# A change to a kernel

A Trainium2 kernel in raw Bass. Each change is traced through the code before it is run; then its result is given, and at the end why.

## The inputs

From the reference program:

~~~python
D_MODEL = 1024
BATCH = 1
SEQ = 1024
DEPTH = 1
DEC_BATCH = 1
DEC_SEQ = 256
PAST_LEN = 128
F32 = jnp.float32
HEAD_DIM = 64
MIX_WIDTH = D_MODEL
N_HEADS_A = MIX_WIDTH // (2 * HEAD_DIM)
WIDTH_A = N_HEADS_A * HEAD_DIM
N_HEADS_B = MIX_WIDTH // (2 * HEAD_DIM)
N_KV_B = N_HEADS_B // 4
WIDTH_B = N_HEADS_B * HEAD_DIM
KV_WIDTH_B = N_KV_B * HEAD_DIM
IN_COLS = 3 * WIDTH_A + WIDTH_B + 2 * KV_WIDTH_B
SPLITS = (WIDTH_A, 2 * WIDTH_A, 3 * WIDTH_A, 3 * WIDTH_A + WIDTH_B, 3 * WIDTH_A + WIDTH_B + KV_WIDTH_B)
DILATED_PATTERNS = ((128, 1), (512, 4), (2048, 16))
ROPE_THETA = 500000.0
ROPE_DIMS_A = HEAD_DIM // 4
AXIAL_THETA = 10000.0
GRID_W = 64
Q_BLOCK = 128
N_GROUPS = 4
EXPERTS_PER_GROUP = 8
N_EXPERTS = N_GROUPS * EXPERTS_PER_GROUP
TOP_K_IN_GROUP = 2
D_EXPERT = D_MODEL // 2
MOE_BLOCK = 128
EPS = 1e-6
NEG = -1e30
kernel_name = 'hybrid_dilated_axial_hmoe_encoder'
_drawn_inputs = setup_inputs
def setup_inputs(seed: int = 0) -> dict:
    key = jax.random.key(seed)
    ks = jax.random.split(key, 26)
    D = D_MODEL
    nrm = jax.random.normal
    return {
        'x_prompt': nrm(ks[0], (BATCH, SEQ, D), F32),
        'x_sample': nrm(ks[1], (DEC_BATCH, DEC_SEQ, D), F32),
        'c_prompt': nrm(ks[2], (BATCH, D), F32),
        'c_sample': nrm(ks[3], (DEC_BATCH, D), F32),
        'ln1_g': 1.0 + 0.05 * nrm(ks[4], (DEPTH, D), F32),
        'ln2_g': 1.0 + 0.05 * nrm(ks[5], (DEPTH, D), F32),
        'w_ada': 0.5 * D ** -0.5 * nrm(ks[6], (DEPTH, D, 6 * D), F32),
        'b_ada': 0.02 * nrm(ks[7], (DEPTH, 6 * D), F32),
        'w_in': D ** -0.5 * nrm(ks[8], (DEPTH, D, IN_COLS), F32),
        'w_out': MIX_WIDTH ** -0.5 * nrm(ks[9], (DEPTH, MIX_WIDTH, D), F32),
        'qn_g': 1.0 + 0.05 * nrm(ks[10], (DEPTH, HEAD_DIM), F32),
        'kn_g': 1.0 + 0.05 * nrm(ks[11], (DEPTH, HEAD_DIM), F32),
        'on_a_g': 1.0 + 0.05 * nrm(ks[12], (DEPTH, WIDTH_A), F32),
        'on_b_g': 1.0 + 0.05 * nrm(ks[13], (DEPTH, WIDTH_B), F32),
        'w_rg': D ** -0.5 * nrm(ks[14], (DEPTH, D, N_GROUPS), F32),
        'b_rg': 0.01 * nrm(ks[15], (DEPTH, N_GROUPS), F32),
        'w_re': D ** -0.5 * nrm(ks[16], (DEPTH, D, N_EXPERTS), F32),
        'b_re': 0.01 * nrm(ks[17], (DEPTH, N_EXPERTS), F32),
        'w1': D ** -0.5 * nrm(ks[18], (DEPTH, N_EXPERTS, D, D_EXPERT), F32),
        'w3': D ** -0.5 * nrm(ks[19], (DEPTH, N_EXPERTS, D, D_EXPERT), F32),
        'w2': D_EXPERT ** -0.5 * nrm(ks[20], (DEPTH, N_EXPERTS, D_EXPERT, D), F32),
        'lnf_g': 1.0 + 0.05 * nrm(ks[21], (D,), F32),
        'w_adaf': 0.5 * D ** -0.5 * nrm(ks[22], (D, 2 * D), F32),
        'b_adaf': 0.02 * nrm(ks[23], (2 * D,), F32),
    }
def setup_inputs(seed=0):
    import zlib
    import numpy as np
    out = dict(_drawn_inputs(seed))
    spreads = {}
    factors = {'ln1_g': 4.974,
     'ln2_g': 3.299,
     'qn_g': 8.0,
     'kn_g': 8.0,
     'on_a_g': 4.43,
     'on_b_g': 4.625,
     'b_rg': 37.895,
     'b_re': 8.0}
    for name, (base, spread) in spreads.items():
        noise = np.random.default_rng([zlib.crc32(name.encode()), seed]).standard_normal(out[name].shape)
        drawn = base * np.exp(spread * noise) if base else spread * noise
        out[name] = jnp.asarray(drawn.astype(out[name].dtype))
    for name, factor in factors.items():
        out[name] = (out[name] * factor).astype(out[name].dtype)
    return out
~~~

## The kernel

This version passes the check below. Parts that the changes do not touch are left out, as marked.

~~~python
from contextlib import ExitStack
import numpy as np
import concourse.bass as bass
from concourse import mybir
F32 = mybir.dt.float32
F32R = mybir.dt.float32r
BF16 = mybir.dt.bfloat16
I32 = mybir.dt.int32
ALU = mybir.AluOpType
ACT = mybir.ActivationFunctionType
AX = mybir.AxisListType
P = 128
D = 1024
KC = D // P
S0, S1 = 1024, 256
T = S0 + S1
NT = T // P
NT0 = S0 // P
HD = 64
NHA = NHB = 8
NKVB = 2
NKH = NHA + NKVB
WA = NHA * HD
IN_COLS = 3 * WA + WA + 2 * NKVB * HD
EPS = 1e-6
NG, EPG, NE, FE = 4, 8, 32, 512
HALF = 512
SCALE = HD ** -0.5
VW = HD + 1
BW = HD + 2
VA = NHA * VW
WIN = 256
NOV = (2 * T) // P - 1
NBLK = NE + NOV
NRAW, NEXTRA = 12, 8
BLOCKS = [(0, 512), (512, 1024), (1024, 1536), (1536, 2048), (2048, 2304)]
class Steps:
    def __init__(self, eng, sem):
        self.eng, self.sem, self.base, self.n = eng, sem, 0, 0
# ... lines 40 to 44 left out
    def enter(self, i, per):
        self.kept, self.per = self.base + self.n, per
        self.base, self.n = i * per + self.kept, 0
    def leave(self, times):
        assert self.n == self.per, (self.n, self.per)
        self.base, self.n = self.kept + times * self.per, 0
class Memory:
    def __init__(self, nc, ctx, prefix):
        self.nc, self.ctx, self.prefix, self.owned = nc, ctx, prefix, []
        ctx.callback(self.release)
# ... lines 55 to 58 left out
    def sb(self, name, shape, dt=F32):
        return self.ctx.enter_context(self.nc.sbuf_tensor(f"{self.prefix}_{name}", shape, dt))
    def ps(self, name, shape=(P, 512), dt=F32):
        return self.ctx.enter_context(self.nc.psum_tensor(f"{self.prefix}_{name}", list(shape), dt))
    def sem(self, name):
        self.owned.append(self.nc.alloc_semaphore(f"{self.prefix}_{name}"))
        return self.owned[-1]
    def sems(self, name, n):
        return [self.sem(f"{name}{i}") for i in range(n)]
def make_identity(nc, eng, ident, sem):
    eng.memset(ident[:], 0.0).then_inc(sem, 1)
# ... lines 70 to 148 stand in the diff
                act.copy(w_hi[:, k, half * WHALF:(half + 1) * WHALF], wraw[:, n % NW, :]).then_inc(hi_ready, 1)
# ... lines 150 to 250 stand in the diff
                    sp.wait_ge(h_ready, t + 1)
# ... lines 252 to 277 stand in the diff
            pool.memset(eps[:], EPS)
            pool.memset(values[:], 1.0)
            make_identity(nc, pool, ident, const_made)
            def rstd_of(t, b):
                pool.wait_ge(ss_ready, t + 1)
                pool.tensor_tensor(ms[:, b:b + 1], ss[:, b:b + 1], eps[:, 0:1], ALU.add).then_inc(ms_ready, 1)
                pool.wait_ge(ms_ready, t + 1)
                pool.tensor_tensor(rstd[:, b:b + 1], ms[:, b:b + 1], neghalf[:, 0:1], ALU.pow).then_inc(rstd_ready, 1)
            rstd_of(0, 0)
            def body(t, b, u, s_next, last):
                if not last:
                    rstd_of(t + 1, 1 - b)
                for j in range(2):
                    w = (8, NKVB)[j]
                    pool.wait_ge(reduced, 2 * t + j + 1)
                    pool.tensor_tensor(ms8[:, 0:w], ss8[:, 0:w], eps[:, 0:w], ALU.add).then_inc(ms8_ready, 1)
                    pool.wait_ge(ms8_ready, 2 * t + j + 1)
                    pool.tensor_tensor(rs8[:, 0:w], ms8[:, 0:w], neghalf[:, 0:w], ALU.pow).then_inc(rs8_ready, 1)
            tiles(pool, body)
        @block.scalar
        def _(act):
            def square(t, b, u):
                act.wait_ge(x_loaded[b], (u + 1) * 16)
                if not isinstance(t, int) or t:
                    act.wait_ge(tp_ready, t)
                act.activation(h[:], x[:, b, :], ACT.Square, scale=D ** -0.5, accum_out=ss[:, b:b + 1]).then_inc(ss_ready, 1)
            def split_hi(t, b):
                act.wait_ge(tp_ready, t + 1)
                act.copy(hT_hi[:, b].rearrange("p k t -> p (k t)")[:, 0:HALF], tp[:, 0:HALF])
                act.copy(hT_hi[:, b].rearrange("p k t -> p (k t)")[:, HALF:D], tp[:, HALF:D]).then_inc(hi_ready, 1)
            square(0, 0, 0)
            split_hi(0, 0)
            def body(t, b, u, s_next, last):
                if not last:
                    square(t + 1, 1 - b, u + b)
                for n in order(last):
                    lo, hi = BLOCKS[n]
                    act.wait_ge(proj_ready[n], t + 1)
                    act.wait_ge(stored[n], (t + 1) * (16 if n < 4 else 32))
# ... lines 317 to 323 stand in the diff
                        act.activation(sq[:, 0:w], pp[n][:, 0:w], ACT.Square, scale=HD ** -0.5).then_inc(squared[n], 1)
                    if n == 2 and not last:
                        split_hi(t + 1, 1 - b)
            for n in range(5):
                act.sem_inc(stored[n], 16 if n < 4 else 32)
            act.sem_inc(staged[4], 1)
            tiles(act, body)
        @block.vector
        def _(dve):
            own = Steps(dve, dve_own)
            def make_h(t, b, u, s):
                dve.wait_ge(rstd_ready, t + 1)
                dve.wait_ge(mods_loaded, 64 + 32 * s)
                dve.scalar_tensor_tensor(out=h[:], in0=x[:, b, :], scalar=rstd[:, b:b + 1], in1=a1[:], op0=ALU.mult,
                                         op1=ALU.mult).then_inc(h_mul, 1)
                dve.wait_ge(h_mul, t + 1)
                dve.tensor_tensor(h[:], h[:], sh1[:], ALU.add).then_inc(h_ready, 1)
            def split_lo(t, b):
                dve.wait_ge(hi_ready, t + 1)
# ... lines 343 to 349 stand in the diff
                dve.wait_ge(copied[n], t + 2)
                dve.wait_ge(staged[(4, 0)[n]], t + 1 + int(last and n == 0))
                dve.wait_ge(rope_loaded[b], (u + 1) * 16)
                dve.tensor_tensor(a, v[:, :, 0:16], cos, ALU.mult)
                dve.tensor_tensor(c[:, :, 0:8], v[:, :, 8:16], sin[:, :, 0:8], ALU.mult)
                own.did(dve.tensor_tensor(c[:, :, 8:16], v[:, :, 0:8], sin[:, :, 8:16], ALU.mult))
                own.wait()
                dve.tensor_tensor(v[:, :, 0:16], a, c, ALU.add).then_inc(staged[n], 1)
            def norm_b(t, b, u, n, last):
# ... lines 359 to 365 stand in the diff
                dve.wait_ge(rs8_ready, 2 * t + j + 1)
                dve.wait_ge(staged[3 if j else 4 if last else 1], t + 1)
                own.did(dve.tensor_tensor(v3, v3, rs8[:, 0:H].unsqueeze(2).to_broadcast([P, H, HD]), ALU.mult))
                own.wait()
                own.did(dve.tensor_tensor(v3, v3, gqk[:, j, :].unsqueeze(1).to_broadcast([P, H, HD]), ALU.mult))
                own.wait()
                cos = rope[:, b, 32:96].unsqueeze(1).to_broadcast([P, H, HD])
                sin = rope[:, b, 96:160].rearrange("p (a c d) -> p a c d", a=2, c=2)
                v5 = v.rearrange("p (h a c d) -> p h a c d", a=2, c=2, d=16)
                s5 = sq[:, 0:W].rearrange("p (h a c d) -> p h a c d", a=2, c=2, d=16)
                dve.tensor_tensor(t1[:, 0:W].rearrange("p (h d) -> p h d", d=HD), v3, cos, ALU.mult)
                for c in range(2):
                    step = dve.tensor_tensor(s5[:, :, :, c, :], v5[:, :, :, 1 - c, :],
                                             sin[:, :, c, :].unsqueeze(1).to_broadcast([P, H, 2, 16]), ALU.mult)
# ... lines 380 to 396 stand in the diff
                pe.wait_ge(h_ready, t + 1)
                if not isinstance(t, int) or t:
                    pe.wait_ge(hT_ready, t)
# ... lines 400 to 405 stand in the diff
                pe.sem_inc(bank_read[n], 1)
            def body(t, b, u, s_next, last):
                pe.wait_ge(hT_ready, t + 1)
                for n in order(last):
                    lo, hi = BLOCKS[n]
                    pe.wait_ge(bank_read[n], t + 1)
                    for k in range(KC):
                        for a, w in ((hT_hi, w_hi), (hT_hi, w_lo), (hT_lo, w_hi)):
                            mm = pe.matmul(pp[n][:, 0:hi - lo], a[:, b, k, :], w[:, k, lo:hi],
                                           start=(k == 0 and w is w_hi and a is hT_hi),
                                           stop=(k == KC - 1 and a is hT_lo))
# ... lines 417 to 422 stand in the diff
    HP, STEPS = NHA // 2, NT0 + 1
    LAST = NHA * STEPS
    PAD = 64
    KW = PAD + S0 + PAD + S1
    SAMPLE = PAD + S0 + PAD
    NGR = STEPS
    with ExitStack() as ctx:
# ... lines 430 to 449 left out
        q_loaded, k_loaded, stored = m.sems("q_loaded", HP), m.sems("k_loaded", HP), m.sems("stored", 2)
# ... lines 451 to 460 left out
        def _(sp):
            def load_heads(hp):
                cols = slice(hp * P, (hp + 1) * P)
# ... lines 464 to 503 left out
        def _(pool):
# ... lines 505 to 508 left out
            for h in range(NHA):
                cols = slice(h * HD, (h + 1) * HD)
# ... lines 511 to 530 left out
        def _(act):
            def split_hi(h):
                cols = slice(h * HD, (h + 1) * HD)
# ... lines 534 to 568 left out
            def keep_turned_b(i):
# ... lines 570 to 575 left out
                dst = kT_b if what == "k" else kL_b
# ... lines 577 to 661 left out
        def _(pe):
# ... lines 663 to 692 left out
            def scores(n):
# ... lines 694 to 699 left out
                for x in range(2):
                    if i == NT0:
                        rows, keys = slice(S0 + x * P, S0 + (x + 1) * P), slice(SAMPLE, SAMPLE + WIN)
                    elif x == 0:
                        rows, keys = slice(i * P, (i + 1) * P), slice(i * P, i * P + WIN)
                    else:
                        g, c = divmod(i, 4)
                        rows, keys = slice(g * 512 + c, (g + 1) * 512, 4), slice(PAD + c, PAD + S0, 4)
# ... lines 708 to 718 left out
            def values(n):
# ... lines 720 to 757 left out
def stage_grouped(nc, kT, kL, v2, parts0, qT0, ident_f, ident, fold, q_dram, branches, o_dram):
    near_dram, far_dram = branches
    G = NHB // NKVB
    UNITS = [(t, kv) for t in range(NT) for kv in range(NKVB)]
    STEPS = [(u, hh) for u, (t, _) in enumerate(UNITS) for hh in (range(G) if t < NT0 else (None,))]
    LAST, NU = len(STEPS), len(UNITS)
# ... lines 764 to 767 left out
    with ExitStack() as ctx:
# ... lines 769 to 788 left out
        tp_ready, hi_kept, lo_kept = m.sems("tp_ready", 2), m.sems("hi_kept", 2), m.sems("lo_kept", 2)
        q_loaded, stored, joined, parts_loaded = (m.sems("q_loaded", 2), m.sems("stored", 2), m.sems("joined", 2),
                                                  m.sems("parts_loaded", 2))
# ... lines 792 to 1107 left out
        w_hi, w_lo = m.sb("w_hi", [P, KC, D], F32R), m.sb("w_lo", [P, KC, D], F32R)
        wraw, o, x = ring[:, 0:KC, :], ring[:, KC:KC + 2, :], ring[:, KC + 2:KC + 4, :]
# ... lines 1110 to 1117 left out
        ident = m.sb("ident", [P, P])
# ... lines 1119 to 1128 left out
        raw_loaded, o_loaded, x_loaded = m.sems("raw_loaded", KC), m.sems("o_loaded", 2), m.sems("x_loaded", 2)
        yp_ready = m.sems("yp_ready", 2)
        block = ctx.enter_context(nc.Block())
        LOOPS = 3
        def tiles(eng, body):
            body(0, 0, 0, 0)
            with eng.Fori(0, LOOPS) as i:
                body(2 * i + 1, 1, i, 0)
                body(2 * i + 2, 0, i + 1, 0)
            for t in range(2 * LOOPS + 1, NT):
                body(t, t % 2, t // 2, int(t >= NT0))
# ... lines 1140 to 1146 left out
            def load_mods(s):
                for dst, v in ((g1, 2), (sh2, 3), (a2, 4)):
                    sp.dma_start(dst[:], mods[s, v, :].unsqueeze(0).to_broadcast([P, D])).then_inc(mods_loaded, 16)
# ... lines 1150 to 1161 left out
            def body(t, b, u, s):
                if not isinstance(t, int) or t + 2 < NT:
                    sp.wait_ge(x1_ready, t + 1)
                    sp.sem_inc(carried, 1)
                    load(t + 2, b)
                sp.wait_ge(h2_ready, t + 1)
                sp.dma_start(h2_dram[bass.ts(t, P), :], h2[:]).then_inc(h2_stored, 16)
                if isinstance(t, int) and t == NT0 - 1:
                    load_mods(1)
# ... lines 1171 to 1185 left out
            def body(t, b, u, s):
                pool.wait_ge(ss_ready, t + 1)
                pool.tensor_tensor(ms[:], ss[:], eps[:], ALU.add).then_inc(ms_ready, 1)
                pool.wait_ge(ms_ready, t + 1)
                pool.tensor_tensor(rstd[:], ms[:], neghalf[:], ALU.pow).then_inc(rstd_ready, 1)
# ... lines 1191 to 1209 left out
            def body(t, b, u, s):
                if not is_last(t):
                    split_hi(t + 1, 1 - b)
                if not isinstance(t, int) or t:
                    keep_h2T(t - 1)
                act.wait_ge(x1_ready, t + 1)
                act.sem_inc(carried, 1)
                act.activation(sq[:], x1[:, bass.ts(t, D)], ACT.Square, scale=D ** -0.5, accum_out=ss[:]).then_inc(ss_ready, 1)
# ... lines 1218 to 1226 left out
            def split_lo(t, b):
                dve.wait_ge(oT_hi_ready, t + 1)
                dve.tensor_tensor(oT_lo[:, b].rearrange("p k t -> p (k t)"), tp[:],
                                  oT_hi[:, b].rearrange("p k t -> p (k t)").bitcast(F32), ALU.subtract).then_inc(oT_ready, 1)
# ... lines 1231 to 1305 left out
def stage_route(nc, extra, extra_loaded, w2, w3, logits, gates, slots, tokens, overflow):
    NCH, CONSTS = 2, 12
# ... lines 1308 to 1328 left out
        before = m.sb("before", [P, NT + 1, NE], BF16)
# ... lines 1330 to 1334 left out
        slot = m.sb("slot", [P, NCH, NT])
        pp = m.ps("pp", (P, (NT + 1) * NE))
        tp = m.ps("tp")
        own_sem, consts, subbed, exped, d_ready, e_ready, sel_ready, pos_ready, places_ready, tokens_ready = (
            m.sem(n) for n in ("own", "consts", "subbed", "exped", "d_ready", "e_ready", "sel_ready", "pos_ready",
                               "places_ready", "tokens_ready"))
# ... lines 1341 to 1474 left out
def stage_experts(nc, raw, raw_loaded, extra, extra_loaded, tokens, h2_dram, w1, w3, w2, y_dram):
    FC = FE // P
    CH, NSPL = D, 6
    with ExitStack() as ctx:
        m = Memory(nc, ctx, "exp")
        w_hi, w_lo = m.sb("w_hi", [P, NSPL, CH], F32R), m.sb("w_lo", [P, NSPL, CH], F32R)
        rows = m.sb("rows", [P, 2], I32)
# ... lines 1482 to 1486 left out
        ident = m.sb("ident", [P, P])
        pa, pb, thp = m.ps("pa"), m.ps("pb"), m.ps("thp")
        py, txp = m.ps("py", (P, D)), m.ps("txp", (P, D))
# ... lines 1490 to 1493 left out
        x_loaded = m.sems("x_loaded", 2)
        block = ctx.enter_context(nc.Block())
        LOOPS = (NE - 6) // 2
        def experts(eng, body, tail=None):
# ... lines 1498 to 1563 left out
            def body(e, b, turn):
                if more(e, 2):
                    pool.wait_ge(tx_ready, e + 1)
                    pool.sem_inc(carried, 1)
                    gather(e + 2, b)
# ... lines 1569 to 1622 left out
        def _(dve):
            def split_lo(e, c):
                to, _ = place(e, c, NSPL)
                dve.wait_ge(hi_done, number(e, c) + 1)
                dve.tensor_tensor(w_lo[:, to, :], raw_at(e, c)[0], w_hi[:, to, :].bitcast(F32), ALU.subtract).then_inc(lo_done, 1)
# ... lines 1628 to 1642 left out
            def body(e, b, turn):
                for c in chunks(e):
                    split_lo(e, c)
                    if first(e) and c == 3:
                        split_xT(0, 0)
                    if c == 2 and not first(e):
                        gate_up(e - 1)
                    if c == 5:
                        split_hT(e - 1)
                    if c == 8 and more(e, 1):
                        split_xT(e + 1, 1 - b)
# ... lines 1654 to 1720 left out
def stage_overflow(nc, tokens, overflow, h2_dram, w1, w3, w2, y_dram):
    FC = FE // P
    with ExitStack() as ctx:
        m = Memory(nc, ctx, "ovf")
        w1_sb, w3_sb, w2_sb = m.sb("w1", [P, KC, FE]), m.sb("w3", [P, KC, FE]), m.sb("w2", [P, FC, D])
        rows = m.sb("rows", [P, 1], I32)
        xg, xT = m.sb("xg", [P, D]), m.sb("xT", [P, KC, P])
        u, hm, hT, y = m.sb("u", [P, FE]), m.sb("hm", [P, FE]), m.sb("hT", [P, FC, P]), m.sb("y", [P, D])
        ident = m.sb("ident", [P, P])
        pa, pb, thp = m.ps("pa"), m.ps("pb"), m.ps("thp")
        py, txp = m.ps("py", (P, D)), m.ps("txp", (P, D))
# ... lines 1732 to 1745 left out
            def body(j):
                sp.wait_ge(y_stored, 16 * (j + 1))
                sp.sem_inc(carried, 1)
                e = sp.value_load(overflow[0:1, bass.ds(j, 1)], min_val=0, max_val=NE - 1)
                for dst, w, k in ((w1_sb, w1, KC), (w3_sb, w3, KC), (w2_sb, w2, FC)):
                    sp.dma_start(dst[:].rearrange("p k n -> p (k n)"),
                                 w[bass.ds(e, 1)].rearrange("e (p k) n -> (e p) (k n)", k=k)).then_inc(w_loaded, 16)
                sp.wait_ge(y_kept, j + 1)
                sp.sem_inc(carried, 1)
                sp.dma_start(y_dram[bass.ts(NE + j, P), :], y[:]).then_inc(y_stored, 16)
                sp.wait_ge(y_stored, 16 * (j + 2))
                sp.sem_inc(carried, 1)
# ... lines 1758 to 1761 left out
            def body(j):
                pool.wait_ge(y_stored, 16 * (j + 1))
                pool.sem_inc(carried, 1)
                pool.tensor_copy(rows[:], tokens[:, bass.ds(NE + j, 1)]).then_inc(rows_ready, 1)
                pool.wait_ge(rows_ready, j + 1)
                pool.sem_inc(carried, 1)
                pool.indirect_dma_start(xg[:], None, h2_dram, bass.IndirectOffsetOnAxis(ap=rows[:], axis=0)
                                        ).then_inc(x_loaded, 16)
# ... lines 1770 to 1772 left out
            def body(j):
                act.wait_ge(ab_ready, 2 * j + 1)
                act.activation(u[:], pa[:], ACT.Silu).then_inc(silued, 1)
                act.wait_ge(y_ready, j + 1)
                act.copy(y[:], py[:]).then_inc(y_kept, 1)
# ... lines 1778 to 1780 left out
            def body(j):
                dve.wait_ge(tx_ready, j + 1)
                dve.tensor_copy(xT[:].rearrange("p k t -> p (k t)"), txp[:]).then_inc(xT_ready, 1)
                dve.wait_ge(ab_ready, 2 * j + 2)
                dve.wait_ge(silued, j + 1)
                dve.tensor_tensor(hm[:], u[:], pb[:], ALU.mult).then_inc(hm_ready, 1)
                dve.wait_ge(th_ready, j + 1)
                dve.tensor_copy(hT[:].rearrange("p k t -> p (k t)"), thp[:]).then_inc(hT_ready, 1)
# ... lines 1789 to 1814 left out
def stage_combine(nc, gates, slots, x1, y_dram, mods, out):
    NY, NM, AHEAD = 3, 3, 4
    with ExitStack() as ctx:
# ... lines 1818 to 1822 left out
        rows = m.sb("rows", [P, NT, 2], I32)
        ident, gate = m.sb("ident", [P, P]), m.sb("gate", [P, NT, 2, P])
        mix = [m.ps(f"mix{i}", (P, D)) for i in range(NM)]
        names = ("eps_made", "id_made", "rows_ready", "gate_ready", "mixed", "gated", "x2_ready", "ms_ready", "rstd_ready", "scaled", "res_ready")
        (eps_made, id_made, rows_ready, gate_ready, mixed, gated, x2_ready, ms_ready, rstd_ready, scaled, res_ready) = (m.sem(n) for n in names)
        y_loaded = m.sems("y_loaded", NT)
        stored, g2_loaded, last_loaded = m.sems("stored", 2), m.sems("g2_loaded", 2), m.sems("last_loaded", 2)
# ... lines 1830 to 1833 left out
        def _(sp):
            def load_mods(s, which):
                for dst, v in which:
                    sp.dma_start(dst[:, s, :], mods[s, v, :].unsqueeze(0).to_broadcast([P, D])).then_inc(
                        (g2_loaded if dst is g2 else last_loaded)[s], 16)
# ... lines 1839 to 1925 left out
def hybrid_encoder_kernel(nc, x_all, c_all, ln1_g, ln2_g, w_ada, b_ada, w_in, w_out, qn_g, kn_g, on_a_g, on_b_g,
                          w_rg, b_rg, w_re, b_re, w1, w3, w2, lnf_g, w_adaf, b_adaf, rope_tab, count_tab, out):
    def scratch(name, shape):
        return nc.dram_tensor(name, shape, F32, kind="Internal").ap()
    mods = scratch("mods", (2, 8, D))
    q, k, v = scratch("q", (T, WA + NHB * HD)), scratch("k", (T, NKH * HD)), scratch("v", (T, VA + NKVB * HD))
    branches = scratch("near", (T, NHA, BW)), scratch("far", (S0, NHA, BW))
    o, h2 = scratch("o", (T, D)), scratch("h2", (T, D))
    y = scratch("y", (NBLK * P, D))
# ... lines 1935 to 1942 stand in the diff
        partsB, qTB = m.sb("parts", [P, NHB, 2, HD], F32R), m.sb("qT", [P, NHB // NKVB, P], F32R)
        ident_f, ident, fold = m.sb("ident_f", [P, P]), m.sb("ident", [P, P], F32R), m.sb("fold", [P, HD])
        stage_dilated(nc, kT, kL, v2, partsB, qTB, ident_f, ident, fold, q, k, v, count_tab, branches, y)
        stage_grouped(nc, kT, kL, v2, partsB, qTB, ident_f, ident, fold, q, branches, o)
    with ExitStack() as ctx:
        m = Memory(nc, ctx, "route")
# ... lines 1949 to 1952 left out
        with ExitStack() as ring_ctx:
            ring = Memory(nc, ring_ctx, "ring")
            raw, raw_loaded = ring.sb("raw", [P, NRAW, D]), ring.sems("raw_loaded", NRAW)
# ... lines 1956 to 1976 left out
def count_table():
# ... lines 1978 to 1980 left out
    key, row = np.arange(WIN)[None, :], np.arange(P)[:, None]
# ... lines 1982 to 2009 left out
~~~

## The check

Each version is built for the chip and then run in the instruction-level simulator with its race detector on. The run must end, and the outputs must be finite and agree with the reference within bounds. A version can fail by a data race, a semaphore race, a deadlock, NaN or inf, wrong values, a read of memory that it has not written, or a refusal by the build. The simulator fills memory that was never written with NaN and refuses most reads of bytes that still belong to an earlier tile. The race detector takes semaphore waits and drains, with what follows from them, as order. Queue order serves between TensorE's matmuls and transposes, except in the row-tile case below; on another engine it does not order a compute instruction's write after an earlier compute instruction's read, whatever the distance. It also counts as data races, when nothing orders them, two engines on one PSUM bank and 32-partition quadrant, reads included; two matmuls from different row tiles of one tiling mode into one bank and quadrant; and two Pool instructions in which different Q7 cores both read or both write the same 16 partitions, the cores being counted from each operand's start partition. A wait on an engine's compute instruction covers its earlier compute instructions. Most reads of SBUF or PSUM bytes last written under another tensor's name are refused, padding included.

## Change 1, to the kernel above

~~~diff
--- before.py
+++ after.py
@@ -70,79 +70,64 @@
     eng.wait_ge(sem, 1)
     eng.affine_select(out=ident[:], in_=ident[:], compare_op=ALU.not_equal, fill=1.0, base=0,
                       pattern=[[-1, P]], channel_multiplier=1).then_inc(sem, 1)
-def stage_modulation(nc, w_hi, w_lo, c_all, w_ada, b_ada, w_adaf, b_adaf, ln1_g, ln2_g, lnf_g, w_in, mods):
-    NR, NW = 6, 2
+def stage_modulation(nc, w_hi, w_lo, cT, first, x_all, c_all, w_ada, b_ada, ln1_g, w_in, rope_tab, qn_g, kn_g, mods):
+    NR, NW = 3, 3
     WHALF = IN_COLS // 2
-    NC, NWC = 8 * KC, 2 * KC
-    vectors = [(w_ada, b_ada, v * D, {1: ln1_g, 4: ln2_g}.get(v)) for v in range(6)] + [
-        (w_adaf, b_adaf, 0, None), (w_adaf, b_adaf, D, lnf_g)]
-    scales = [v for v in range(8) if vectors[v][3] is not None]
+    NV, NC, NWC = 2, 2 * KC, 2 * KC
     with ExitStack() as ctx:
         m = Memory(nc, ctx, "mod")
         ring = m.sb("ring", [P, NR, D])
         wraw = m.sb("wraw", [P, NW, WHALF])
         c_sb = m.sb("c", [2, D])
-        cT = m.sb("cT", [P, KC, 2])
         ident = m.sb("ident", [2, 2])
-        bias, norm_w, row = m.sb("bias", [2, 2, D]), m.sb("norm_w", [2, D]), m.sb("row", [2, 2, D])
+        norm_w, row = m.sb("norm_w", [2, D]), m.sb("row", [2, NV, D])
         pc = m.ps("pc")
         pm = [m.ps(f"pm{i}", [2, D]) for i in range(2)]
         names = ("c_loaded", "silued", "id_made", "cT_ready", "cT_copied", "ring_used", "hi_ready", "lo_ready", "row_ready",
-                 "scaled", "norm_w_loaded")
+                 "scaled", "norm_w_loaded", "row_stored", "pad_made")
         (c_loaded, silued, id_made, cT_ready, cT_copied, ring_used, hi_ready, lo_ready, row_ready,
-         scaled, norm_w_loaded) = (m.sem(n) for n in names)
+         scaled, norm_w_loaded, row_stored, pad_made) = (m.sem(n) for n in names)
         ring_loaded, raw_loaded = m.sems("ring_loaded", NR), m.sems("raw_loaded", NW)
-        bias_loaded, row_stored = m.sems("bias_loaded", 2), m.sems("row_stored", 2)
+        bias_loaded = m.sems("bias_loaded", 2)
         block = ctx.enter_context(nc.Block())
         @block.sync
         def _(sp):
             sp.dma_start(c_sb[:], c_all).then_inc(c_loaded, 16)
-            def load_w_in(n):
+            for n in range(NC):
+                v, k = divmod(n, KC)
+                if n >= NR:
+                    sp.wait_ge(ring_used, n - NR + 1)
+                sp.dma_start(ring[:, n % NR, :], w_ada.rearrange("(p k) n -> p k n", k=KC)[:, k, v * D:(v + 1) * D]
+                             ).then_inc(ring_loaded[n % NR], 16)
+            for n in range(NWC):
                 k, half = divmod(n, 2)
                 if n >= NW:
                     sp.wait_ge(lo_ready, n - NW + 1)
                 sp.dma_start(wraw[:, n % NW, :], w_in.rearrange("(p k) n -> p k n", k=KC)[:, k, half * WHALF:(half + 1) * WHALF]
                              ).then_inc(raw_loaded[n % NW], 16)
-            for n in range(NC):
-                v, k = divmod(n, KC)
-                w, _, col, _ = vectors[v]
-                if n >= NR:
-                    sp.wait_ge(ring_used, n - NR + 1)
-                sp.dma_start(ring[:, n % NR, :], w.rearrange("(p k) n -> p k n", k=KC)[:, k, col:col + D]
-                             ).then_inc(ring_loaded[n % NR], 16)
-                if n % (NC // NWC) == 0:
-                    load_w_in(n // (NC // NWC))
+                if n == NW:
+                    first.load_tiles(sp, x_all, rope_tab, qn_g, kn_g)
+                if n == NWC - 3:
+                    sp.wait_ge(row_stored, 32)
+                    first.load_mods(sp, mods, 0)
         @block.gpsimd
         def _(pool):
-            def load_bias(v):
-                _, b, col, norm = vectors[v]
-                if v >= 2:
-                    pool.wait_ge(row_ready, v - 1)
-                pool.dma_start(bias[:, v % 2, :], b[col:col + D].unsqueeze(0).to_broadcast([2, D])).then_inc(bias_loaded[v % 2], 16)
-                if norm is not None:
-                    if scales.index(v):
-                        pool.wait_ge(scaled, scales.index(v))
-                    pool.dma_start(norm_w[:], norm[:].unsqueeze(0).to_broadcast([2, D])).then_inc(norm_w_loaded, 16)
-            load_bias(0)
-            load_bias(1)
+            for v in range(NV):
+                pool.dma_start(row[:, v, :], b_ada[v * D:(v + 1) * D].unsqueeze(0).to_broadcast([2, D])).then_inc(bias_loaded[v], 16)
+            pool.dma_start(norm_w[:], ln1_g[:].unsqueeze(0).to_broadcast([2, D])).then_inc(norm_w_loaded, 16)
             pool.memset(ident[:], 0.0).then_inc(id_made, 1)
             pool.wait_ge(id_made, 1)
             pool.affine_select(out=ident[:], in_=ident[:], compare_op=ALU.not_equal, fill=1.0, base=0,
                                pattern=[[-1, 2]], channel_multiplier=1).then_inc(id_made, 1)
-            for v in range(8):
-                if v in scales:
-                    pool.wait_ge(scaled, scales.index(v) + 1)
-                else:
-                    pool.wait_ge(row_ready, v + 1)
-                pool.dma_start(mods[:, v, :], row[:, v % 2, :]).then_inc(row_stored[v % 2], 16)
-                if v + 2 < 8:
-                    load_bias(v + 2)
-            for b in range(2):
-                pool.wait_ge(row_stored[b], 16 * 4)
+            pool.wait_ge(row_ready, 1)
+            pool.dma_start(mods[:, 0, :], row[:, 0, :]).then_inc(row_stored, 16)
+            pool.wait_ge(scaled, 1)
+            pool.dma_start(mods[:, 1, :], row[:, 1, :]).then_inc(row_stored, 16)
+            pool.wait_ge(row_stored, 32)
         @block.scalar
         def _(act):
             act.wait_ge(c_loaded, 16)
-            act.activation(row[:, 0, :], c_sb[:], ACT.Silu).then_inc(silued, 1)
+            act.activation(c_sb[:], c_sb[:], ACT.Silu).then_inc(silued, 1)
             for n in range(NWC):
                 k, half = divmod(n, 2)
                 act.wait_ge(raw_loaded[n % NW], 16 * (n // NW + 1))
@@ -150,101 +135,130 @@
         @block.vector
         def _(dve):
             dve.wait_ge(cT_ready, 1)
-            dve.tensor_copy(cT[:].rearrange("p k s -> p (k s)"), pc[:, 0:2 * KC]).then_inc(cT_copied, 1)
-            def split_lo(n):
+            dve.tensor_copy(cT[:, 0:2 * KC], pc[:, 0:2 * KC]).then_inc(cT_copied, 1)
+            for v in range(NV):
+                dve.wait_ge(ring_used, (v + 1) * KC)
+                dve.wait_ge(bias_loaded[v], 16)
+                dve.tensor_tensor(row[:, v, :], row[:, v, :], pm[v][:], ALU.add).then_inc(row_ready, 1)
+            dve.wait_ge(row_ready, 2)
+            dve.wait_ge(norm_w_loaded, 16)
+            dve.scalar_tensor_tensor(out=row[:, 1, :], in0=row[:, 1, :], scalar=1.0, in1=norm_w[:], op0=ALU.add, op1=ALU.mult
+                                     ).then_inc(scaled, 1)
+            for n in range(NWC):
                 k, half = divmod(n, 2)
                 cols = slice(half * WHALF, (half + 1) * WHALF)
                 dve.wait_ge(hi_ready, n + 1)
-                dve.tensor_tensor(w_lo[:, k, cols], wraw[:, n % NW, :], w_hi[:, k, cols].bitcast(F32),
-                                  ALU.subtract).then_inc(lo_ready, 1)
-            for v in range(8):
-                for n in range(v * NWC // 8, (v + 1) * NWC // 8):
-                    split_lo(n)
-                dve.wait_ge(ring_used, (v + 1) * KC)
-                dve.wait_ge(bias_loaded[v % 2], 16 * (v // 2 + 1))
-                if v >= 2:
-                    dve.wait_ge(row_stored[v % 2], 16 * (v // 2))
-                dve.tensor_tensor(row[:, v % 2, :], pm[v % 2][:], bias[:, v % 2, :], ALU.add).then_inc(row_ready, 1)
-                if v in scales:
-                    dve.wait_ge(row_ready, v + 1)
-                    dve.wait_ge(norm_w_loaded, 16 * (scales.index(v) + 1))
-                    dve.scalar_tensor_tensor(out=row[:, v % 2, :], in0=row[:, v % 2, :], scalar=1.0, in1=norm_w[:], op0=ALU.add,
-                                             op1=ALU.mult).then_inc(scaled, 1)
+                dve.tensor_tensor(w_lo[:, k, cols], wraw[:, n % NW, :], w_hi[:, k, cols].bitcast(F32), ALU.subtract).then_inc(lo_ready, 1)
         @block.tensor
         def _(pe):
             pe.wait_ge(silued, 1)
             pe.wait_ge(id_made, 2)
             for k in range(KC):
-                mm = pe.transpose(pc[:, 2 * k:2 * k + 2], row[:, 0, k:D:KC], ident[:])
+                mm = pe.transpose(pc[:, 2 * k:2 * k + 2], c_sb[:, k:D:KC], ident[:])
             mm.then_inc(cT_ready, 1)
             pe.wait_ge(cT_copied, 1)
             for n in range(NC):
                 v, k = divmod(n, KC)
                 pe.wait_ge(ring_loaded[n % NR], 16 * (n // NR + 1))
-                if v >= 2 and k == 0:
-                    pe.wait_ge(row_ready, v - 1)
                 for j in range(D // HALF):
-                    mm = pe.matmul(pm[v % 2][:, j * HALF:(j + 1) * HALF], cT[:, k, :], ring[:, n % NR, j * HALF:(j + 1) * HALF],
+                    mm = pe.matmul(pm[v][:, j * HALF:(j + 1) * HALF], cT[:, 2 * k:2 * k + 2], ring[:, n % NR, j * HALF:(j + 1) * HALF],
                                    start=(k == 0), stop=(k == KC - 1))
                 mm.then_inc(ring_used, 1)
-def stage_projection(nc, w_hi, w_lo, x_all, mods, rope_tab, qn_g, kn_g, q_dram, k_dram, v_dram):
+class First:
+    def __init__(self, m):
+        self.x, self.rope = m.sb("x", [P, 2, D]), m.sb("rope", [P, 2, 160])
+        self.a1, self.sh1, self.gqk = m.sb("a1", [P, D]), m.sb("sh1", [P, D]), m.sb("gqk", [P, 2, HD])
+        self.x_loaded, self.rope_loaded = m.sems("x_loaded", 2), m.sems("rope_loaded", 2)
+        self.mods_loaded = m.sem("mods_loaded")
+    def load_tiles(self, sp, x_all, rope_tab, qn_g, kn_g):
+        for t in range(2):
+            sp.dma_start(self.x[:, t, :], x_all[t * P:(t + 1) * P, :]).then_inc(self.x_loaded[t], 16)
+            sp.dma_start(self.rope[:, t, :], rope_tab[t * P:(t + 1) * P, :]).then_inc(self.rope_loaded[t], 16)
+        sp.dma_start(self.gqk[:, 0, :], qn_g[:].unsqueeze(0).to_broadcast([P, HD])).then_inc(self.mods_loaded, 16)
+        sp.dma_start(self.gqk[:, 1, :], kn_g[:].unsqueeze(0).to_broadcast([P, HD])).then_inc(self.mods_loaded, 16)
+    def load_mods(self, sp, mods, s):
+        sp.dma_start(self.sh1[:], mods[s, 0, :].unsqueeze(0).to_broadcast([P, D])).then_inc(self.mods_loaded, 16)
+        sp.dma_start(self.a1[:], mods[s, 1, :].unsqueeze(0).to_broadcast([P, D])).then_inc(self.mods_loaded, 16)
+def stage_projection(nc, w_hi, w_lo, cT, first, x_all, mods, rope_tab, w_ada, b_ada, w_adaf, b_adaf, ln2_g, lnf_g, q_dram, k_dram, v_dram):
+    CW, KS, NR, LAG = 256, 4, 2, 0
     with ExitStack() as ctx:
         m = Memory(nc, ctx, "prj")
-        x = m.sb("x", [P, 2, D])
-        rope = m.sb("rope", [P, 2, 160])
+        x, rope, a1, sh1, gqk = first.x, first.rope, first.a1, first.sh1, first.gqk
+        x_loaded, rope_loaded, mods_loaded = first.x_loaded, first.rope_loaded, first.mods_loaded
         h = m.sb("h", [P, D])
         hT_hi, hT_lo = m.sb("hT_hi", [P, 2, KC, P], F32R), m.sb("hT_lo", [P, 2, KC, P], F32R)
-        stage = m.sb("stage", [P, IN_COLS])
+        stage = m.sb("stage", [P, IN_COLS - WA])
         values = m.sb("values", [P, NHA, VW])
-        a1, sh1 = m.sb("a1", [P, D]), m.sb("sh1", [P, D])
         sq, t1 = m.sb("sq", [P, 512]), m.sb("t1", [P, 512])
         t1b = m.sb("t1b", [P, 128])
-        gqk = m.sb("gqk", [P, 2, HD])
         ident = m.sb("ident", [P, P])
         ss, ms, rstd = m.sb("ss", [P, 2]), m.sb("ms", [P, 2]), m.sb("rstd", [P, 2])
         ss8, ms8, rs8 = m.sb("ss8", [P, 8]), m.sb("ms8", [P, 8]), m.sb("rs8", [P, 8])
         neghalf, eps = m.sb("neghalf", [P, 8]), m.sb("eps", [P, 8])
         tp = m.ps("tp", (P, D))
         pp = [m.ps(f"pp{n}") for n in range(5)]
-        names = ("const_made", "mods_loaded", "ss_ready", "ms_ready", "rstd_ready", "h_mul", "h_ready", "tp_ready",
+        names = ("const_made", "ss_ready", "ms_ready", "rstd_ready", "h_mul", "h_ready", "tp_ready",
                  "hi_ready", "hT_ready", "reduced", "ms8_ready", "rs8_ready", "dve_own")
-        (const_made, mods_loaded, ss_ready, ms_ready, rstd_ready, h_mul, h_ready, tp_ready, hi_ready, hT_ready, reduced,
+        (const_made, ss_ready, ms_ready, rstd_ready, h_mul, h_ready, tp_ready, hi_ready, hT_ready, reduced,
          ms8_ready, rs8_ready, dve_own) = (m.sem(n) for n in names)
-        x_loaded, rope_loaded = m.sems("x_loaded", 2), m.sems("rope_loaded", 2)
         proj_ready, copied, squared = m.sems("proj_ready", 5), m.sems("copied", 5), m.sems("squared", 5)
         staged, stored = m.sems("staged", 5), m.sems("stored", 5)
         block = ctx.enter_context(nc.Block())
         bank_read = copied[:3] + squared[3:]
-        LOOPS, LAST = 3, NT - 1
-        def tiles(eng, body, steps=None, per=None):
-            with eng.Fori(0, LOOPS) as i:
-                if steps:
-                    steps.enter(i, per)
-                for b in range(2):
-                    body(2 * i + b, b, i, 0, False)
-                if steps:
-                    steps.leave(LOOPS)
-            for t in range(2 * LOOPS, NT):
+        LAST = NT - 1
+        PLACE = (slice(0, 512), slice(512, 1024), None, slice(1024, 1536), slice(1536, 1792))
+        vectors = [(w_ada, b_ada, v * D, {4: ln2_g}.get(v)) for v in range(2, 6)] + [(w_adaf, b_adaf, 0, None), (w_adaf, b_adaf, D, lnf_g)]
+        PARTS = [(v, part) for v in range(len(vectors)) for part in range(D // CW)]
+        SCALED = [i for i, (v, _) in enumerate(PARTS) if vectors[v][3] is not None]
+        NSLOT = len(PARTS) * KC // KS
+        ring = m.sb("ring", [P, NR, KS, CW])
+        row, norm_w = m.sb("row", [2, 2, CW]), m.sb("norm_w", [2, CW])
+        pm = m.ps("pm", (P, HALF))
+        ring_loaded, bias_loaded = m.sems("ring_loaded", NR), m.sems("bias_loaded", 2)
+        ring_used, row_ready, scaled, norm_w_loaded, row_stored = (
+            m.sem(n) for n in ("ring_used", "row_ready", "scaled", "norm_w_loaded", "row_stored"))
+        def tiles(eng, body):
+            for t in range(NT):
                 body(t, t % 2, t // 2, int(t + 1 >= NT0), t == LAST)
         def order(last):
             return (3, 4, 0, 1, 2) if last else (0, 1, 2, 3, 4)
-        stores = [(q_dram, 0, 0, 512), (k_dram, 0, 512, 1024), (v_dram, 0, 0, VA), (q_dram, 512, 1536, 2048)]
+        stores = [(q_dram, 0, WA), (k_dram, 0, WA), (v_dram, 0, VA), (q_dram, WA, WA)]
         @block.sync
         def _(sp):
             def load_x(t, b):
                 sp.dma_start(x[:, b, :], x_all[bass.ts(t, P), :]).then_inc(x_loaded[b], 16)
             def load_rope(t, b):
                 sp.dma_start(rope[:, b, :], rope_tab[bass.ts(t, P), :]).then_inc(rope_loaded[b], 16)
-            def load_mods(s):
-                sp.dma_start(sh1[:], mods[s, 0, :].unsqueeze(0).to_broadcast([P, D])).then_inc(mods_loaded, 16)
-                sp.dma_start(a1[:], mods[s, 1, :].unsqueeze(0).to_broadcast([P, D])).then_inc(mods_loaded, 16)
-            load_x(0, 0)
-            load_mods(0)
-            sp.dma_start(gqk[:, 0, :], qn_g[:].unsqueeze(0).to_broadcast([P, HD])).then_inc(mods_loaded, 16)
-            sp.dma_start(gqk[:, 1, :], kn_g[:].unsqueeze(0).to_broadcast([P, HD])).then_inc(mods_loaded, 16)
-            load_rope(0, 0)
-            load_x(1, 1)
-            load_rope(1, 1)
+            def load_ring(i):
+                part, c = divmod(i, KC // KS)
+                v, col = PARTS[part]
+                w, _, c0, _ = vectors[v]
+                if i >= NR:
+                    sp.wait_ge(ring_used, i - NR + 1)
+                sp.dma_start(ring[:, i % NR], w.rearrange("(p k) n -> p k n", k=KC)[:, c * KS:(c + 1) * KS, c0 + col * CW:c0 + (col + 1) * CW]
+                             ).then_inc(ring_loaded[i % NR], 16)
+            def load_bias(i):
+                v, part = PARTS[i]
+                _, b, c0, norm = vectors[v]
+                cols = slice(c0 + part * CW, c0 + (part + 1) * CW)
+                if i >= 2:
+                    sp.wait_ge(row_stored, 16 * (i - 1))
+                sp.dma_start(row[:, i % 2, :], b[cols].unsqueeze(0).to_broadcast([2, CW])).then_inc(bias_loaded[i % 2], 16)
+                if i in SCALED:
+                    if SCALED.index(i):
+                        sp.wait_ge(scaled, SCALED.index(i))
+                    sp.dma_start(norm_w[:], norm[part * CW:(part + 1) * CW].unsqueeze(0).to_broadcast([2, CW])).then_inc(norm_w_loaded, 16)
+            def store_row(i):
+                v, part = PARTS[i]
+                if i in SCALED:
+                    sp.wait_ge(scaled, SCALED.index(i) + 1)
+                else:
+                    sp.wait_ge(row_ready, i + 1)
+                sp.dma_start(mods[:, 2 + v, part * CW:(part + 1) * CW], row[:, i % 2, :]).then_inc(row_stored, 16)
+            for i in range(NR):
+                load_ring(i)
+            load_bias(0)
+            load_bias(1)
             def body(t, b, u, s_next, last):
                 peeled = isinstance(t, int)
                 if not peeled or t + 2 < NT:
@@ -252,26 +266,35 @@
                     load_x(t + 2, b)
                 if peeled and t == NT0 - 2:
                     sp.wait_ge(h_ready, NT0)
-                    load_mods(1)
+                    first.load_mods(sp, mods, 1)
                 for n in order(last):
+                    slot = 5 * t + order(last).index(n) + NR
+                    if slot < NSLOT:
+                        load_ring(slot)
+                    slot -= NR + LAG
+                    if slot >= 2 and slot % 2 == 0 and slot <= NSLOT:
+                        store_row(slot // 2 - 1)
+                    if slot >= 2 and slot % 2 == 1 and slot // 2 + 1 < len(PARTS):
+                        load_bias(slot // 2 + 1)
                     if n == 4:
                         sp.wait_ge(staged[4], t + 2)
-                        sp.dma_start(k_dram[bass.ts(t, P), WA:WA + 128], stage[:, 2048:2176]).then_inc(stored[4], 16)
-                        sp.dma_start(v_dram[bass.ts(t, P), VA:VA + 128], stage[:, 2176:2304]).then_inc(stored[4], 16)
+                        sp.dma_start(k_dram[bass.ts(t, P), WA:WA + 128], stage[:, 1536:1664]).then_inc(stored[4], 16)
+                        sp.dma_start(v_dram[bass.ts(t, P), VA:VA + 128], stage[:, 1664:1792]).then_inc(stored[4], 16)
                         continue
-                    dst, c, lo, hi = stores[n]
+                    dst, c, w = stores[n]
                     if n == 2:
                         sp.wait_ge(copied[n], t + 2)
                     else:
                         sp.wait_ge(staged[n], t + 1)
-                    rows = values[:].rearrange("p h d -> p (h d)") if n == 2 else stage[:, lo:hi]
-                    sp.dma_start(dst[bass.ts(t, P), c:c + hi - lo], rows).then_inc(stored[n], 16)
+                    rows = values[:].rearrange("p h d -> p (h d)") if n == 2 else stage[:, PLACE[n]]
+                    sp.dma_start(dst[bass.ts(t, P), c:c + w], rows).then_inc(stored[n], 16)
                 if not peeled or t + 2 < NT:
                     load_rope(t + 2, b)
             tiles(sp, body)
             for n in range(4):
                 sp.wait_ge(stored[n], 16 * (NT + 1))
             sp.wait_ge(stored[4], 32 * (NT + 1))
+            sp.wait_ge(row_stored, 16 * len(PARTS))
         @block.gpsimd
         def _(pool):
             pool.memset(neghalf[:], -0.5)
@@ -317,7 +340,7 @@
                     if n == 2:
                         act.copy(values[:, :, 0:HD], pp[n][:].rearrange("p (h d) -> p h d", d=HD)).then_inc(copied[n], 1)
                     else:
-                        act.copy(stage[:, lo:hi], pp[n][:, 0:hi - lo]).then_inc(copied[n], 1)
+                        act.copy(stage[:, PLACE[n]], pp[n][:, 0:hi - lo]).then_inc(copied[n], 1)
                     if n >= 3:
                         w = (512, 128)[n - 3]
                         act.wait_ge(staged[7 - n], t + 1)
@@ -343,7 +366,7 @@
                 dve.tensor_tensor(hT_lo[:, b].rearrange("p k t -> p (k t)"), tp[:],
                                   hT_hi[:, b].rearrange("p k t -> p (k t)").bitcast(F32), ALU.subtract).then_inc(hT_ready, 1)
             def rope_a(t, b, u, n, last):
-                v = stage[:, BLOCKS[n][0]:BLOCKS[n][1]].rearrange("p (h d) -> p h d", d=HD)
+                v = stage[:, PLACE[n]].rearrange("p (h d) -> p h d", d=HD)
                 a, c = (z[:, 0:128].rearrange("p (h d) -> p h d", d=16) for z in (t1, t1b))
                 cos = rope[:, b, 0:16].unsqueeze(1).to_broadcast([P, 8, 16])
                 sin = rope[:, b, 16:32].unsqueeze(1).to_broadcast([P, 8, 16])
@@ -359,7 +382,7 @@
                 j = n - 3
                 H = (8, NKVB)[j]
                 W = H * HD
-                v = stage[:, BLOCKS[n][0]:BLOCKS[n][0] + W]
+                v = stage[:, PLACE[n].start:PLACE[n].start + W]
                 v3 = v.rearrange("p (h d) -> p h d", d=HD)
                 dve.wait_ge(squared[n], t + 2)
                 dve.tensor_reduce(ss8[:, 0:H], sq[:, 0:W].rearrange("p (h d) -> p h d", d=HD), AX.X, ALU.add).then_inc(reduced, 1)
@@ -380,17 +403,29 @@
                 own.did(step)
                 own.wait()
                 dve.tensor_tensor(v, t1[:, 0:W], sq[:, 0:W], ALU.add).then_inc(staged[n], 1)
+            def take_row(i):
+                dve.wait_ge(ring_used, (i + 1) * KC // KS)
+                dve.wait_ge(bias_loaded[i % 2], 16 * (i // 2 + 1))
+                r = row[:, i % 2, :]
+                dve.tensor_tensor(r, r, pm[0:2, 0:CW], ALU.add).then_inc(row_ready, 1)
+                if i in SCALED:
+                    dve.wait_ge(row_ready, i + 1)
+                    dve.wait_ge(norm_w_loaded, 16 * (SCALED.index(i) + 1))
+                    dve.scalar_tensor_tensor(out=r, in0=r, scalar=1.0, in1=norm_w[:], op0=ALU.add, op1=ALU.mult).then_inc(scaled, 1)
             make_h(0, 0, 0, 0)
             split_lo(0, 0)
             def body(t, b, u, s_next, last):
                 if not last:
                     make_h(t + 1, 1 - b, u + b, s_next)
                 for n in order(last):
+                    slot = 5 * t + order(last).index(n)
+                    if slot and slot % (KC // KS) == 0 and slot <= NSLOT:
+                        take_row(slot * KS // KC - 1)
                     if n != 2:
                         (norm_b if n >= 3 else rope_a)(t, b, u, n, last)
                     elif not last:
                         split_lo(t + 1, 1 - b)
-            tiles(dve, body, own, 2 * 8)
+            tiles(dve, body)
         @block.tensor
         def _(pe):
             def transposes(t):
@@ -400,6 +435,16 @@
                 for k in range(KC):
                     mm = pe.transpose(tp[:, k * P:(k + 1) * P], h[:, k:D:KC], ident[:])
                 mm.then_inc(tp_ready, 1)
+            def modulate(i):
+                if i >= NSLOT:
+                    return
+                part, c = divmod(i, KC // KS)
+                pe.wait_ge(ring_loaded[i % NR], 16 * (i // NR + 1))
+                if part and c == 0:
+                    pe.wait_ge(row_ready, part)
+                for k in range(KS):
+                    mm = pe.matmul(pm[0:2, 0:CW], cT[:, 2 * (c * KS + k):2 * (c * KS + k) + 2], ring[:, i % NR, k, :], start=(c + k == 0), stop=(c * KS + k == KC - 1))
+                mm.then_inc(ring_used, 1)
             pe.wait_ge(const_made, 2)
             transposes(0)
             for n in range(5):
@@ -417,6 +462,7 @@
                     mm.then_inc(proj_ready[n], 1)
                     if n == 2 and not last:
                         transposes(t + 1)
+                    modulate(5 * t + order(last).index(n))
             tiles(pe, body)
 def stage_dilated(nc, kT_b, kL_b, v2_b, parts_b, qT_b, ident_f, ident, fold, q_dram, k_dram, v_dram, count_tab, branches, y_dram):
     near_dram, far_dram = branches
@@ -1935,8 +1981,9 @@
     with ExitStack() as ctx:
         m = Memory(nc, ctx, "in")
         w_hi, w_lo = m.sb("w_hi", [P, KC, IN_COLS], F32R), m.sb("w_lo", [P, KC, IN_COLS], F32R)
-        stage_modulation(nc, w_hi, w_lo, c_all, w_ada, b_ada, w_adaf, b_adaf, ln1_g, ln2_g, lnf_g, w_in, mods)
-        stage_projection(nc, w_hi, w_lo, x_all, mods, rope_tab, qn_g, kn_g, q, k, v)
+        cT, first = m.sb("cT", [P, 2 * KC + 0]), First(m)
+        stage_modulation(nc, w_hi, w_lo, cT, first, x_all, c_all, w_ada, b_ada, ln1_g, w_in, rope_tab, qn_g, kn_g, mods)
+        stage_projection(nc, w_hi, w_lo, cT, first, x_all, mods, rope_tab, w_ada, b_ada, w_adaf, b_adaf, ln2_g, lnf_g, q, k, v)
     with ExitStack() as ctx:
         m = Memory(nc, ctx, "kv")
         kT, kL, v2 = m.sb("kT", [P, NKVB, T], F32R), m.sb("kL", [P, NKVB, T], F32R), m.sb("v2", [P, NT, NKVB, 2, HD], F32R)
~~~

### Trace

1. Hunks in the diff's order.
   - `stage_modulation`: only vectors 0 and 1 are computed (`NV, NC, NWC = 2, 16, 16`), with `NR, NW = 3, 3`. The bias lands in `row`, silu runs in place in `c_sb`, and `cT` comes from the caller. SP prefetches through `first`.
   - `class First`: `x`, `rope`, `a1`, `sh1`, `gqk` and their semaphores, owned by memory "in".
   - `stage_projection`: vectors 2 to 7 in 256-column parts, with new `ring`, `row`, `norm_w`, PSUM `pm` and semaphores. `stage` is shortened to 1792 columns with `PLACE`. `tiles` is fully unrolled.
   - SP gets `load_ring`, `load_bias`, `store_row`; DVE gets `take_row`; PE gets `modulate`.
   - The caller allocates `cT` and `First(m)`.

2. SBUF, bytes per partition.
   - Shared: `w_hi` and `w_lo` take 2*8*2304*4 = 147456; `First` takes 8192+1280+4096+4096+512 = 18176; `cT` 64. Sum 165696.
   - Modulation adds ring 12288, wraw 13824, c 4096, ident 8, norm_w 4096, row 8192 = 42504, giving 208200.
   - Projection adds h 4096, hT pair 16384, stage 7168, values 2080, sq and t1 4096, t1b 512, ident 512, three 8-byte tensors 24, three 32-byte ones 96, neghalf and eps 64, ring 8192, row 2048, norm_w 1024 = 46296, giving 211992.
   - The Trainium skill's SBUF page leaves about 208 KiB, about 212,800 bytes. The margin is about 800 bytes; rounding the tiny tensors to 32 bytes costs 72. It fits on the printed allocations.

3. PSUM. Modulation: `pc` 1 bank, two `pm` of 2 banks, 5 in all. Projection: `tp` 2, `pp` 5, `pm` 1, exactly 8 banks of 2 KiB.

4. Modulation ring. Load n waits `ring_used` n-2, so slot n%3 has been consumed; PE waits `16 * (n // NR + 1)`. For n=15: slot 0, value 96, the sixth load of that slot. `wraw` load n waits `lo_ready` n-2, which is chunk n-3 done. DVE's subtract follows ACT's copy through `hi_ready`, so both readers are covered.

5. Modulation rows. The bias DMA writes `row[:, v]`; DVE waits `bias_loaded[v]` and `ring_used` 8 or 16, then adds `pm[v]`. Row 1 is scaled after `row_ready` 2 and `norm_w_loaded` 16. Pool stores row 0 after `row_ready` 1 and row 1 after `scaled` 1. The two stores share `row_stored`, but both waits ask for 32, the full sum. Could SP's wait at n=13 starve anything? From SP the stores need only the `c_sb` load and the 16 ring loads, all issued earlier. It ends.

6. `silued` orders the in-place silu before the transposes. `c_sb[:, k:D:KC]` puts row 8p+k on partition p, matching `"(p k) n -> p k n"`; `cT[:, 2k:2k+2]` holds it. `cT` keeps one name in both stages, so its read in `modulate` is of bytes written under that name.

7. `First` counts. `gqk` gives 32 and `load_mods(0)` 32, so `make_h`'s 64 means all four landed. `load_mods(1)` waits `h_ready` 8, reached after `make_h(7)`, and brings 96, which `make_h(8)` asks for. This also guards `a1` and `sh1` against overwriting. Tiles 0 and 1 give `x_loaded` and `rope_loaded` 16 each; tile 2's load follows as before. These semaphores belong to "in", so modulation's release does not own them.

8. Part arithmetic. `vectors` has 6 entries, `PARTS` 24, `NSLOT` 48. `{4: ln2_g}` falls at list index 2, stored to `mods` row 4; `lnf_g` at index 5, row 7. `SCALED` is 8..11 and 20..23. There are 50 slots; PE uses 0..47, and `take_row(23)` and `store_row(23)` come at slot 48, tile 9 index 3. Nothing is dropped.

9. `pm` handover. `modulate(0)` and `modulate(1)` build part 0; `start` is true only at c=k=0, `stop` at product 7. DVE's `take_row(0)` at slot 2 waits `ring_used` 2; PE's `modulate(2)` waits `row_ready` 1. The middle part 12 uses slots 24 and 25, with `row_ready` 12 before slot 24 and `ring_used` 26 before the read. No PE write overlaps a DVE read in that bank; no other group uses it. DVE has one PSUM input.

10. Could that be a cycle? PE at even slot s waits DVE's `take_row(s/2-1)` at DVE slot s, which needs PE slots below s and a bias issued by SP at slot s-3. DVE's preceding operation, at slot s-1, needs projections or transposes that PE issued by slot s-1 (transposes precede `modulate` at n=2). Closed.

11. SP ring waits. SP at slot s loads s+2 and waits `ring_used` s+1, PE's `modulate(s)`. The stores that ACT needs at slot s are the previous tile's, already issued. At t=0, slot 0: PE needs only the prefetched tile 0. At slot 45 SP loads ring 47 after `ring_used` 46. No backward dependence.

12. Row recycling. `load_bias(i)` comes at slot 2i-1 and waits `row_stored` 16*(i-1); stores through i-2 have been issued, the last at slot 2i-2. So the value is the complete total, and the slot's former row has left. For i=2: slot 3, value 16. For i=23: slot 45, value 352, stores 0..21. `take_row(23)` asks `bias_loaded[1]` 192, its twelfth load. Parts 22 and 23 have their stores waited in the final 384.

13. `norm_w` closes more tightly: `load_bias(9)` at SP slot 17 waits `scaled` 1, produced by DVE at slot 18, a later slot. Does DVE need SP's remaining work at slot 17? Slot 18 is tile 3, n=3; `take_row(8)` precedes `norm_b`. Before it comes `split_lo(4)`, fed by PE's transposes and ACT's `split_hi`; ACT's copy of n=2 needs only tile 2's store. `ring_used` 18 needs ring 17, issued at SP slot 15; bias 8 was issued at slot 15. No cycle.

14. The tile edge is the harder case: `load_bias(10)` at slot 19 (tile 3, n=4) waits `scaled` 2 from DVE slot 20 (tile 4, index 0), behind `make_h(5)`. Its `x` was requested at the start of SP's body 3, and `norm_b` of tile 3 n=4 needs only earlier stores. PE slot 19's ring was loaded at SP slot 17. In the last tile, `load_bias(23)` at slot 45 waits `take_row(22)` at slot 46, behind `norm_b` n=3, which needs tile 8's store. Part 20 waits `scaled` 4, long past. All end.

15. `store_row(i)` at slot 2i+2 waits DVE's `take_row(i)` at the same slot, before DVE's tile work there. At slot 40, `make_h(9)` uses `x` requested in body 7. Closed.

16. `load_mods(1)` in SP body 6 waits `h_ready` 8 from DVE body 6. DVE body 5 ends with slot 29; `take_row(13)` there needs ring 27 and bias 13, issued at SP slot 25. Reached.

17. `stage`: 512+512+512+256 = 1792. `PLACE[4]` is 1536..1792; the stores split it at 1664. ACT copies, rope, norm and stores all use the new places; n=2 uses `values`. Unrolling gives `Steps` plain counts from base 0; its method bodies are left out, but the old peeled tail also used it with integers.

18. DRAM: stores touch `mods` rows 2..7, `load_mods(1)` reads rows 0 and 1. The final wait `16 * len(PARTS)` covers later readers.

19. Weighing. No fault is found. The riskiest new access is the `norm_w` reload, where SP waits on a later DVE slot; it is closed because all that DVE needs from SP to reach that `take_row` was issued at earlier slots. The reuse of `pm` is closed by `pe.wait_ge(row_ready, part)`. What remains is the SBUF margin of about 800 bytes. The forecast is a pass.

Verdict before the run: it passes the check (chance of passing: 85 in 100).

### Result

The version passed the check. It also gave the right result on a Trainium2 chip.

## Why change 1 passed

A near version deadlocked:

~~~text
DeadlockException: Deadlock detected!
simulate(): machine quiescent with 7 timeline(s) still parked — deadlock:
  Core 0: DVE waits for PL, PL waits for DVE.
  The program has branches, so an instruction said to be still to come may never run.
  Core 0: DVE is stuck at I-1052 (EventSemaphore, just before kernel.py:363): prj_rstd_ready (Sem108) is 1 and must be >= 2. PL I-568 (TensorTensor, kernel.py:282) would add 1, but comes 3 instructions after I-562, where PL is stuck; 8 more instructions would add to it.
[cut]
~~~

From that version to this one (the hunks that bear on the fault; 7 others are left out):

~~~diff
--- before.py
+++ after.py
@@ -238,6 +238,26 @@
                 sp.dma_start(ring[:, i % NR], w.rearrange("(p k) n -> p k n", k=KC)[:, c * KS:(c + 1) * KS, c0 + col * CW:c0 + (col + 1) * CW]
                              ).then_inc(ring_loaded[i % NR], 16)
+            def load_bias(i):
+                v, part = PARTS[i]
+                _, b, c0, norm = vectors[v]
+                cols = slice(c0 + part * CW, c0 + (part + 1) * CW)
+                if i >= 2:
+                    sp.wait_ge(row_stored, 16 * (i - 1))
+                sp.dma_start(row[:, i % 2, :], b[cols].unsqueeze(0).to_broadcast([2, CW])).then_inc(bias_loaded[i % 2], 16)
+                if i in SCALED:
+                    if SCALED.index(i):
+                        sp.wait_ge(scaled, SCALED.index(i))
+                    sp.dma_start(norm_w[:], norm[part * CW:(part + 1) * CW].unsqueeze(0).to_broadcast([2, CW])).then_inc(norm_w_loaded, 16)
+            def store_row(i):
+                v, part = PARTS[i]
+                if i in SCALED:
+                    sp.wait_ge(scaled, SCALED.index(i) + 1)
+                else:
+                    sp.wait_ge(row_ready, i + 1)
+                sp.dma_start(mods[:, 2 + v, part * CW:(part + 1) * CW], row[:, i % 2, :]).then_inc(row_stored, 16)
             for i in range(NR):
                 load_ring(i)
+            load_bias(0)
+            load_bias(1)
             def body(t, b, u, s_next, last):
                 peeled = isinstance(t, int)
@@ -252,4 +272,9 @@
                     if slot < NSLOT:
                         load_ring(slot)
+                    slot -= NR + LAG
+                    if slot >= 2 and slot % 2 == 0 and slot <= NSLOT:
+                        store_row(slot // 2 - 1)
+                    if slot >= 2 and slot % 2 == 1 and slot // 2 + 1 < len(PARTS):
+                        load_bias(slot // 2 + 1)
                     if n == 4:
                         sp.wait_ge(staged[4], t + 2)
@@ -281,33 +307,6 @@
                 pool.wait_ge(ms_ready, t + 1)
                 pool.tensor_tensor(rstd[:, b:b + 1], ms[:, b:b + 1], neghalf[:, 0:1], ALU.pow).then_inc(rstd_ready, 1)
-            def load_bias(i):
-                v, part = PARTS[i]
-                _, b, c0, norm = vectors[v]
-                cols = slice(c0 + part * CW, c0 + (part + 1) * CW)
-                if i >= 2:
-                    pool.wait_ge(row_stored, 16 * (i - 1))
-                pool.dma_start(row[:, i % 2, :], b[cols].unsqueeze(0).to_broadcast([2, CW])).then_inc(bias_loaded[i % 2], 16)
-                if i in SCALED:
-                    if SCALED.index(i):
-                        pool.wait_ge(scaled, SCALED.index(i))
-                    pool.dma_start(norm_w[:], norm[part * CW:(part + 1) * CW].unsqueeze(0).to_broadcast([2, CW])).then_inc(norm_w_loaded, 16)
-            def store_row(i):
-                v, part = PARTS[i]
-                if i in SCALED:
-                    pool.wait_ge(scaled, SCALED.index(i) + 1)
-                else:
-                    pool.wait_ge(row_ready, i + 1)
-                pool.dma_start(mods[:, 2 + v, part * CW:(part + 1) * CW], row[:, i % 2, :]).then_inc(row_stored, 16)
             rstd_of(0, 0)
-            load_bias(0)
-            load_bias(1)
-            def row_slots(t):
-                return range(5 * t * KS // KC, 5 * (t + 1) * KS // KC)
             def body(t, b, u, s_next, last):
-                for i in row_slots(t):
-                    if i >= 1 and i <= len(PARTS):
-                        store_row(i - 1)
-                    if i >= 1 and i + 1 < len(PARTS):
-                        load_bias(i + 1)
                 if not last:
                     rstd_of(t + 1, 1 - b)
~~~

The place where this most easily breaks is the wait for a finished row. `store_row(0)` needs `row_ready` 1, which comes from DVE's `take_row(0)` at slot 2. In tile 0 that stands behind `make_h(1)`, which waits for `rstd_ready` 2. Only Pool's `rstd_of(1)` supplies that.

In the near version Pool ran the row traffic. `row_slots(0)` is `range(0, 2)`, so i = 1 calls `store_row(0)` before `rstd_of(t + 1, 1 - b)`. Pool waits for `row_ready`, DVE for `rstd_ready`. The message shows this cycle: `prj_rstd_ready` is 1 and must be at least 2, and the next increment lies on Pool beyond I-562. That I-562 belongs to `store_row(0)` is likely; the message does not print its wait.

Here `store_row` and `load_bias` run on SP, with `store_row(slot // 2 - 1)` at slot 2 for row 0. Pool's printed body begins with `rstd_of` and waits for no row. SP has by then issued ring parts 0 to 4 and tile 0's stores for n = 0 and 1, and tiles 0 and 1 were prefetched, so nothing DVE needs to reach `take_row(0)` lies behind SP's wait. The deciding rule, from code and message: an in-order engine must not wait for a result whose producer needs a later instruction of that engine.

The trace in hindsight. The forecast was right. Steps 10 to 16 decided it: they place each SP row wait against the DVE slot that answers it, and step 15 covers the wait that moved from Pool to SP. The trace ranked the `norm_w` reload as riskiest and did not spell out that Pool must stay free for `rstd_of`.

The recount gives the same 211992 bytes, 8 PSUM banks, 48 slots, `load_bias(i)` at slot 2i-1, and `scaled` 7 for part 23. The pass settles the margin of step 2 and the cycles doubted in steps 10 to 16. Step 17 rested on the unprinted bodies of `Steps`; step 2 on printed allocations alone.

To carry over. When side work with semaphore waits is added to an in-order engine, check whether the producer of each awaited value first needs something that this engine issues later. Here the row stores belonged on SP at the matching slot, not on Pool ahead of `rstd_of`.
